# A change to a kernel

A Trainium2 kernel in raw Bass. Each change is traced through the code before it is run; then its result is given, and at the end why.

## The inputs

From the reference program:

~~~python
D_MODEL = 1024
BATCH = 1
SEQ = 256
DEPTH = 2
N_META = 16
N_A_LAYERS = DEPTH // 2
N_B_LAYERS = DEPTH - N_A_LAYERS
N_HEADS = 8
HEAD_DIM = D_MODEL // N_HEADS
N_KV_HEADS = 2
GROUP = N_HEADS // N_KV_HEADS
ROPE_THETA = 500000.0
IDX_HEADS = 4
IDX_DIM = 64
INDEX_TOPK = 256
Q_BLOCK = 128
PEER_HEADS = 8
PEER_QUERY_DIM = 256
PEER_HALF = PEER_QUERY_DIM // 2
N_KEYS = 128
N_EXPERTS = N_KEYS * N_KEYS
PEER_TOPK = 16
PEER_CHUNK = 128
RMS_EPS = 1e-6
A_Q = N_HEADS * HEAD_DIM
A_K = N_KV_HEADS * HEAD_DIM
A_V = N_KV_HEADS * HEAD_DIM
A_QI = IDX_HEADS * IDX_DIM
A_KI = IDX_DIM
A_WI = IDX_HEADS
A_COLS = A_Q + A_K + A_V + A_QI + A_KI + A_WI
A_SPLITS = [A_Q, A_Q + A_K, A_Q + A_K + A_V, A_Q + A_K + A_V + A_QI, A_Q + A_K + A_V + A_QI + A_KI]
kernel_name = "yoco_dsa_stickbreak_peer_meta"
_drawn_inputs = setup_inputs
def setup_inputs(seed: int = 0) -> dict:
    key = jax.random.key(seed)
    ks = jax.random.split(key, 20)
    f32 = jnp.float32
    hd = N_HEADS * HEAD_DIM
    def nrm(k, shape, scale):
        return jax.random.normal(k, shape, f32) * scale
    def gain(k, shape):
        return 1.0 + 0.02 * jax.random.normal(k, shape, f32)
    return {
        "x": nrm(ks[0], (BATCH, SEQ, D_MODEL), 1.0),
        "meta_tokens": nrm(ks[1], (N_META, D_MODEL), 1.0),
        "a_norm": gain(ks[2], (N_A_LAYERS, D_MODEL)),
        "a_w_in": nrm(ks[3], (N_A_LAYERS, D_MODEL, A_COLS), D_MODEL ** -0.5),
        "a_q_norm": gain(ks[4], (N_A_LAYERS, HEAD_DIM)),
        "a_k_norm": gain(ks[5], (N_A_LAYERS, HEAD_DIM)),
        "a_w_o": nrm(ks[6], (N_A_LAYERS, hd, D_MODEL), hd ** -0.5),
        "kv_norm": gain(ks[7], (D_MODEL,)),
        "kv_w": nrm(ks[8], (D_MODEL, 2 * N_KV_HEADS * HEAD_DIM), D_MODEL ** -0.5),
        "b_norm": gain(ks[9], (N_B_LAYERS, D_MODEL)),
        "b_w_q": nrm(ks[10], (N_B_LAYERS, D_MODEL, hd), D_MODEL ** -0.5),
        "b_w_o": nrm(ks[11], (N_B_LAYERS, hd, D_MODEL), hd ** -0.5),
        "ffn_norm": gain(ks[12], (DEPTH, D_MODEL)),
        "peer_w_q": nrm(ks[13], (DEPTH, D_MODEL, PEER_HEADS * PEER_QUERY_DIM), D_MODEL ** -0.5),
        "peer_subkeys": nrm(ks[14], (DEPTH, 2, N_KEYS, PEER_HALF), PEER_HALF ** -0.5),
        "peer_u": nrm(ks[15], (DEPTH, N_EXPERTS, D_MODEL), D_MODEL ** -0.5),
        "peer_v": nrm(ks[16], (DEPTH, N_EXPERTS, D_MODEL), 0.1),
    }
def setup_inputs(seed=0):
    import zlib
    import numpy as np
    out = dict(_drawn_inputs(seed))
    spreads = {}
    factors = {'a_q_norm': 8.0, 'a_k_norm': 8.0, 'kv_norm': 4.544, 'b_norm': 8.0, 'ffn_norm': 5.525}
    for name, (base, spread) in spreads.items():
        noise = np.random.default_rng([zlib.crc32(name.encode()), seed]).standard_normal(out[name].shape)
        drawn = base * np.exp(spread * noise) if base else spread * noise
        out[name] = __import__('jax').numpy.asarray(drawn.astype(out[name].dtype))
    for name, factor in factors.items():
        out[name] = (out[name] * factor).astype(out[name].dtype)
    return out
~~~

## The kernel

This version passes the check below. Parts that the changes do not touch are left out, as marked.

~~~python
from contextlib import ExitStack
import concourse.bass as bass
from concourse import mybir
F32 = mybir.dt.float32
U32 = mybir.dt.uint32
ALU = mybir.AluOpType
ACT = mybir.ActivationFunctionType
AX = mybir.AxisListType
P = 128
D = 1024
KC = D // P
META = 16
TILES = 3
NT = [META, P, P]
OFF = [0, META, META + P]
T = META + 2 * P
KEYS = [META, META + P, T]
# ... lines 18 to 21 left out
TOPK = 64
# ... lines 23 to 26 left out
SEL = 16
# ... lines 28 to 31 left out
NEG = -1.0e30
# ... lines 33 to 39 left out
XC = META + P
class Chain:
    def __init__(self, eng, sem):
        self.eng, self.sem, self.n = eng, sem, 0
# ... lines 44 to 48 left out
    def do(self, ins):
        self.mark(ins)
        self.need()
def build(nc, x, meta, a_norm, a_w_in, a_q_norm, a_k_norm, a_w_o, kv_norm, kv_w, b_norm, b_w_q, b_w_o,
          ffn_norm, peer_w_q, peer_subkeys, peer_u, peer_v, rope, out):
    u_rows = peer_u.rearrange("l e d -> (l e) d")
    v_rows = peer_v.rearrange("l e d -> (l e) d")
    with ExitStack() as ctx:
        def sb(name, cols, dt=F32, rows=P):
            return ctx.enter_context(nc.sbuf_tensor(name, [rows, cols], dt))
        def sem(name):
            return ctx.enter_context(nc.semaphore(name))
# ... lines 61 to 69 left out
        hx = hx_t[:, :].rearrange("p (i d) -> p i d", d=D)
        x1_t = sb("x_norm_T", KC * XC)
        xT = x1_t[:, :].rearrange("p (c n) -> p c n", n=XC)
# ... lines 73 to 82 left out
        dg_t = sb("diagonals", 16 * P)
# ... lines 84 to 92 left out
        q_t = [sb("q_T0", HEADS * META), sb("q_T1", HEADS * P), sb("q_T2", HEADS * P)]
# ... lines 94 to 97 left out
        o_t = [sb("heads_T0", HEADS * META), sb("heads_T", HEADS * P)]
        oT = [a[:, :].rearrange("p (h n) -> p h n", h=HEADS) for a in o_t]
        oT = [oT[0], oT[1], oT[1]]
        PJ = {1: s_t[:, 0:1920], 0: xr_t[:, 0:1920], 2: re_t[:, 256:2176]}
        PJ = {(i, part): a for i, a in PJ.items() for part in ("x", "k", "qa", "qb")}
        PJ[0, "q"], PJ[2, "q"], PJ[2, "k"] = xr_t[:, 0:Q_COLS], xr_t[:, 2 * D:2 * D + Q_COLS], s_t[:, D:D + 1280]
        PJ = {k: a.rearrange("p (b d) -> p b d", d=P) for k, a in PJ.items()}
# ... lines 105 to 117 left out
        BIAS0 = sb("bias_T0", META)
# ... lines 119 to 123 left out
        g_rows = xr_t[:, 2560:2688]
        gcol = sb("gain_columns", 40)
        sk_rows = xr_t[:, 2048:2560].rearrange("p (m d) -> p m d", d=P)
        skT_t = sb("subkeys_T", 4 * P)
        skT = skT_t[:, :].rearrange("p (m k) -> p m k", k=P)
        ident = sb("ident", P)
        ones = sb("ones", 1)
        iota16 = sb("iota16", SEL)
        XS = sb("select_tokens", P)
        XSEL = sb("tokens_of_rows", META)
# ... lines 134 to 140 left out
        pick = sb("pick", SEL, U32)
# ... lines 142 to 147 left out
        GE = sb("gate_exp", SEL)
# ... lines 149 to 161 left out
        m8 = sb("max8", 8)
        s_x = [sem(f"s_x{i}") for i in range(TILES)]
        s_small = sem("s_small")
        s_rope = sem("s_rope")
        s_win = [sem(f"s_win{c}") for c in range(8)]
        s_wb = [sem(f"s_wb{k}") for k in range(WB)]
        s_wbu = sem("s_wbu")
        s_wqu = sem("s_wqu")
        s_h0 = sem("s_h0")
        s_h0s = sem("s_h0s")
        s_h0S = sem("s_h0S")
# ... lines 173 to 178 stand in the diff
        s_ssq = sem("s_ssq")
        s_ms = sem("s_ms")
        s_root = sem("s_root")
        s_rstd = sem("s_rstd")
        s_xh = sem("s_xh")
        s_xhT = sem("s_xhT")
        s_xT = sem("s_xT")
        s_proj = sem("s_proj")
        s_pj = sem("s_pj")
        s_pjd = sem("s_pjd")
        s_hms = sem("s_hms")
# ... lines 190 to 232 left out
        PARTS = {p: n + 1 for n, p in enumerate(((1, "x"), (0, "x"), (0, "k"), (1, "k"), (1, "qa"), (1, "qb"),
                                                 (2, "x"), (2, "k"), (2, "q"), (0, "q")))}
        EVICTED = {p: n + 1 for n, p in enumerate(((1, "x"), (0, "x"), (1, "qa"), (1, "qb"), (2, "x"), (2, "q"), (0, "q")))}
        COPIED = {0: 1, 1: 2, 2: 3}
        NORMED = {p: n + 1 for n, p in enumerate(((0, "k"), (1, "k"), (1, "qa"), (1, "qb"), (2, "k"), (2, "q"), (0, "q")))}
        INDEXED = {1: 1, 0: 2, 2: 3}
        TURNED = {p: n + 1 for n, p in enumerate(("x", "k", (1, "qa"), (1, "qb"), (2, "x"), (2, "k"), (2, "q"), (0, "q")))}
        WITH_Q = {(1, "qa"): 1, (1, "qb"): 2, (2, "q"): 3, (0, "q"): 4}
# ... lines 241 to 245 left out
                 [("a_wo", m) for m in range(8)] + [("pq0", m) for m in range(16)] + \
                 ([("kv", m) for m in range(4)] + [("b_wq", m) for m in range(8)] +
                  [("b_wo", m) for m in range(8)] + [("pq1", m) for m in range(16)]) * 2
        EVENTS = {}
        for _l, _i in ((0, 1), (0, 2), (1, 1), (1, 2)):
            for _k, _m in ((("pq", 4),) if _l == 0 else (("kv", 2), ("bq", 2), ("pq", 4))):
                for _q in range(_m):
                    EVENTS[_l, _i, _k, _q] = len(EVENTS)
        SCORES = {}
        for _l, _i, _n in ((0, 1, 4), (0, 2, 4), (0, 0, 1), (1, 1, 4), (1, 2, 4)):
            for _q in range(_n):
# ... lines 257 to 263 stand in the diff
        def pv_bank(l, i, g):
            return 4 if (l, i) == (0, 1) else 3
        def logit_banks(l, i, g):
            n, keys = NT[i], KEYS[i]
            if (l, i) == (0, 1):
                return bank[:n, 2 - 2 * g:4 - 2 * g, :].rearrange("p b (t k) -> p (b t) k", k=256)[:, :, :keys]
            return bank[:n, 0:4, :keys]
        def weights_at(l, i, g):
            return XH[:, :].rearrange("p (j m) -> p j m", m=512) if (l, i, g) == (0, 1, 1) else PT
        def logits_at(l, i, g):
            return R4 if (l, i, g) == (0, 1, 1) else L
        PTD = {(0, 1): 0, (0, 2): 2, (1, 1): 4, (1, 2): 6}
        FIN = {(0, 1): 1, (0, 0): 2, (0, 2): 3, (1, 1): 4, (1, 2): 5}
        HEAD_RANGE = {"q": (0, 8), "qa": (0, 4), "qb": (4, 8), "k": (8, 10)}
        def first_block(l, i, kind):
            at = {"wo": 0, "pq": 8} if l == 0 else {"kv": 0, "bq": 4, "wo": 12, "pq": 20}
# ... lines 280 to 285 left out
        for _m in range(1, NG):
            for _p in range(ROUTE_STEPS):
                _at = (15 if _m == 2 else max(16 * (_m - 1) - 3, 0)) + _p
                ROUTE_AT.setdefault(divmod(_at, 16), []).append((_m, _p))
        ENDS = {7: (0, 1), 8: (0, 0), 16: (0, 2), 24: (1, 1), 32: (1, 2)}
        def half_work(l, i, g, slots):
            return [(k, name, l, i, g) for k, name in zip(slots, ("logits", "soft_a", "soft_b", "turn", "turned", "pv"))] + \
                ([(slots[2] + 1, "soft_c", l, i, g), (slots[2] + 2, "soft_d", l, i, g)] if l else [])
        def norm_work(k, kind, i):
            return [(k, "norm", kind, i), (k + 1, "xhT", kind, i), (k + 2, "xT", kind, i)]
        def blocks_work(name, what, blocks, slots):
# ... lines 297 to 303 stand in the diff
                     (17, "qk_a", 0, "q"), (17, "qk", 0, "q"), (19, "qk_b", 0, "q"), (20, "qkT", 0, "q"), (20, "qk_out", 0, "q")] +
                    blocks_work("pq", (0, 1), range(8, 12), (15, 17, 19, 21)) + [(23, "scores", 0, 1, 2)] +
                    half_work(0, 0, 0, (24, 24, 24, 25, 25, 26)) + half_work(0, 0, 1, (27, 27, 27, 28, 28, 29)) +
                    blocks_work("pq", (0, 1), range(12, 16), (24, 26, 28, 29)) + [(30, "scores", 0, 1, 3)] +
                    half_work(0, 2, 0, (31, 31, 33, 35, 37, 38)) + half_work(0, 2, 1, (40, 40, 42, 44, 46, 47)) +
                    blocks_work(*wo, range(0, 4), (48, 51, 53, 56)) + [(58, "res", 0, 2, 0)] +
                    blocks_work(*wo, range(4, 8), (59, 61, 64, 67)) + [(69, "res", 0, 2, 1)] +
                    norm_work(70, "f0", 0) + [(71, "xrow0"), (72, "xrow", 0, 0)] +
                    norm_work(72, "f0", 2) + [(74, "xrow", 0, 2)] +
                    blocks_work(*pq, range(16), (75, 77, 79, 81, 83, 84, 86, 88, 90, 92, 94, 96, 98, 100, 102, 104)) +
                    [(84, "scores", 0, 2, 0), (91, "scores", 0, 2, 1), (98, "scores", 0, 2, 2), (106, "scores", 0, 2, 3),
                     (106, "scores", 0, 0, 0)])
        def attention_b(i):
            wo, pq = ("wo", (1, i)), ("pq", (1, i))
            return ((norm_work(18, "b", 0) if i == 1 else []) + norm_work(20 if i == 1 else 19, "b", i) +
# ... lines 319 to 324 left out
                    blocks_work(*pq, range(16), (92, 94, 95, 97, 98, 100, 101, 103, 104, 106, 107, 109, 110, 112, 113, 115)) +
                    [(99, "scores", 1, i, 0), (105, "scores", 1, i, 1), (111, "scores", 1, i, 2), (117, "scores", 1, i, 3)])
        work = {}
        for first, steps in ((0, attention_a()), (9, attention_b(1)), (17, attention_b(2))):
            for slot, *what in steps:
                work.setdefault(GROUPS[first + slot // 16], []).append((slot % 16, *what))
        def gaps(steps, n, slot):
            for k, name, *what in work.get(GROUPS[n], ()):
                if k == slot and name in steps:
                    steps[name](*what)
        block = ctx.enter_context(nc.Block())
# ... lines 336 to 352 stand in the diff
                    sp.dma_start(qg[:, :], a_q_norm.broadcast_to([P, P])).then_inc(s_rope, 16)
                    sp.dma_start(kg[:, :], a_k_norm.broadcast_to([P, P])).then_inc(s_rope, 16)
                if part == "k":
                    sp.dma_start(hx[:, 2, :], x[0, P:2 * P, :]).then_inc(s_x[2], 16)
            sp.dma_start(grow[:, :], ffn_norm[0:1].broadcast_to([P, D])).then_inc(s_grow, 16)
            rows = {"a_wo": a_w_o[0], "b_wo": b_w_o[0], "pq0": peer_w_q[0], "pq1": peer_w_q[1], "kv": kv_w,
                    "b_wq": b_w_q[0]}
            rows = {k: w.rearrange("(c p) n -> p c n", p=P) for k, w in rows.items()}
            for b, (kind, m) in enumerate(STREAM):
                if b >= WB:
                    sp.wait_ge(s_wbu, b - WB + 1)
                if b == STEPS[1, 1]:
                    sp.wait_ge(s_xr, 3)
                    sp.dma_start(grow[:, :], ffn_norm[1:2].broadcast_to([P, D])).then_inc(s_grow, 16)
                at, cols = 2 * (m % 4), 512 * (m // 4)
                if STEPS[0, 1] + 8 <= b < STEPS[0, 1] + 12:
                    at, cols = 4 * (m % 2), 256 * (m // 2)
                    sp.dma_start(wb1[:, b % WB, :, :], rows[kind][:, at:at + 4, cols:cols + 256]).then_inc(s_wb[b % WB], 16)
                else:
                    sp.dma_start(wb[:, b % WB, :, :], rows[kind][:, at:at + 2, cols:cols + 512]).then_inc(s_wb[b % WB], 16)
            for i in (1, 2):
                sp.wait_ge(s_fin, FIN[1, i])
                sp.dma_start(out[0, (i - 1) * P:i * P, :], hx[:, i, :]).then_inc(s_out, 16)
            sp.wait_ge(s_out, 32)
# ... lines 377 to 392 stand in the diff
                               base=P + META, pattern=[[-1, T + 1]], channel_multiplier=1)
            pool.affine_select(out=BIAS0[:META, :], in_=BIAS0[:META, :], compare_op=ALU.is_ge,
                               fill=NEG, base=0, pattern=[[-1, META]], channel_multiplier=1).then_inc(s_const, 1)
            for h in range(HEADS):
                c.do(pool.affine_select(out=XSEL[:, :], in_=XSEL[:, :], compare_op=ALU.not_equal, fill=1.0,
                                        base=-META * h, pattern=[[-1, META]], channel_multiplier=1))
            pool.sem_inc(s_const, 1)
            def gather(table, ids, k, slot):
                pool.indirect_dma_start(
                    out=ring[:, slot, :], out_offset=None, in_=table,
                    in_offset=bass.IndirectOffsetOnAxis(ap=ids[:, k:k + 1], axis=0)).then_inc(s_ld[slot], 16)
# ... lines 404 to 426 left out
        def _(act):
            c = Chain(act, s_actc)
            A = act.activation
            def norm(kind, i):
# ... lines 431 to 435 left out
                if kind == "a":
                    act.wait_ge(s_x[i], 16)
                elif kind == "b":
                    act.wait_ge(s_fin, FIN[0, i])
                else:
                    act.wait_ge(s_res, WO_CHUNK[0 if kind == "f0" else 1, i or 2] + 2)
                A(XH[:n, :], hx[:n, i, :], ACT.Square, accum_out=SSQ[:n, k:k + 1]).then_inc(s_ssq, 1)
                act.wait_ge(s_ms, k + 1)
                A(RT[:n, k:k + 1], MS[:n, k:k + 1], ACT.Sqrt).then_inc(s_root, 1)
                act.wait_ge(s_rstd, k + 1)
                A(XH[:n, :], hx[:n, i, :], ACT.Copy, scale=RS[:n, k:k + 1]).then_inc(s_xh, 1)
# ... lines 447 to 452 stand in the diff
                    for h in range(8):
                        ins = A(JUNKQ[:n, h, :], src[:, h, :], ACT.Square, accum_out=own[:n, h:h + 1])
                elif part == "k":
                    A(pj[:n, 8:10, :], bank[:n, b, 0:256].rearrange("p (h d) -> p h d", d=P), ACT.Copy)
                    A(V[:n, i, :], bank[:n, b, 256:512], ACT.Copy).then_inc(s_pjd, 1)
                    return
                elif part != "x":
                    h0 = HEAD_RANGE[part][0]
                    A(pj[:n, h0:h0 + 4, :], bank[:n, b, :].rearrange("p (h d) -> p h d", d=P), ACT.Copy)
                    for h in range(4):
                        ins = A(JUNK[:n, h0 + h, :], bank[:n, b, P * h:P * h + P], ACT.Square, accum_out=hs[:n, h0 + h:h0 + h + 1])
                elif i == 0:
                    ins = A(pj[:n, 14, 0:64], bank[:n, b, 0:64], ACT.Copy)
                else:
                    A(pj[:n, 12:15, :].rearrange("p b d -> p (b d)")[:, 0:320], bank[:n, b, 0:320], ACT.Copy)
                    ins = A(WI[:n, i, :], bank[:n, b, 320:324], ACT.Copy)
                ins.then_inc(s_pj, 1)
            def qk(i, part):
# ... lines 471 to 473 left out
                A(own[:n, 20 + h0:20 + h1], own[:n, h0:h1], ACT.Sqrt).then_inc(s_hroot, 1)
            def qk_out(i, part):
                n, (h0, h1) = NT[i], HEAD_RANGE[part]
                act.wait_ge(s_qkT, TURNED[i, part])
                if part in ("qa", "qb"):
                    src = bank[:, 4 if part == "qa" else 5, :].rearrange("p (h n) -> p h n", n=n)
# ... lines 480 to 483 left out
            def select(i):
# ... lines 485 to 492 left out
            def soft(l, i, g):
# ... lines 494 to 499 left out
                else:
                    c.do(A(E4[:n, :, :keys], E4[:n, :, :keys], ACT.Exp, scale=-1.0))
                    A(E4[:n, :, :keys], E4[:n, :, :keys], ACT.Ln, bias=1.0).then_inc(s_e2, 1)
            def soft_d(l, i, g):
# ... lines 504 to 506 left out
            def turned(l, i, g):
# ... lines 508 to 510 left out
                if (l, i, g) == (0, 1, 0):
                    A(weights_at(l, i, g)[:META, 0, :GROUP * n], bank[:META, turn_bank(l, i, g, 0), :GROUP * n], ACT.Copy).then_inc(s_PTd, 1)
# ... lines 513 to 517 left out
            def pq(l, i, m):
                if m % 4 < 3:
                    return
                q, e, se = m // 4, EVENTS[l, i, "pq", m // 4], SCORES[l, i, m // 4]
                w = XC if (l, i) == (0, 2) else P
                b = 2 + 2 * (e % 2)
                act.wait_ge(s_wbu, first_block(l, i, "pq") + m + 1)
                if se:
                    act.wait_ge(s_s, se - 1)
                if (l, i, q) == (0, 1, 0):
                    A(QT[:, 0, 2:4, 0:P], bank[:, b + 1, 0:2 * P].rearrange("p (m n) -> p m n", n=P), ACT.Copy).then_inc(s_ev, 1)
                    return
                src = bank[:, b:b + 2, 0:2 * w].rearrange("p b (m n) -> p b m n", n=w)
                if w == XC:
                    A(QM[:, :, :].rearrange("p c (h t) -> p h c t", t=META)[:, 2 * q:2 * q + 2], src[:, :, :, 0:META], ACT.Copy)
                A(QT[:, q % 2, :, 0:w].rearrange("p (b m) n -> p b m n", b=2), src, ACT.Copy).then_inc(s_ev, 1)
# ... lines 534 to 549 left out
            def first_head():
                act.wait_ge(s_wbu, first_block(0, 1, "pq") + 2)
# ... lines 552 to 555 left out
            def kv(i, m):
                if m < 3:
                    return
                e = EVENTS[1, i, "kv", 0]
                act.wait_ge(s_wbu, first_block(1, i, "kv") + 4)
                a, w = (0, META + P) if i == 1 else (META + P, P)
                A(kT[:, :, a:a + w], bank[:, 2:4, :w], ACT.Copy).then_inc(s_ev, 1)
                if i == 1:
                    A(V[:META, 0, :], bank[:META, 5, 0:256], ACT.Copy)
                A(V[:, i, :], bank[:, 4, 0:256], ACT.Copy).then_inc(s_ev, 1)
            def bq(i, m):
                if m % 4 < 3:
                    return
                e = EVENTS[1, i, "bq", m // 4]
                act.wait_ge(s_wbu, first_block(1, i, "bq") + m + 1)
# ... lines 571 to 577 stand in the diff
            project(0, "x")
            norm("a", 2)
            qk(0, "k")
            select(1)
            qk(1, "k")
            project(1, "qa")
            qk(1, "qa")
            project(1, "qb")
            qk_out(1, "qa")
            qk(1, "qb")
            A(GE[:, 0:1], ones[:, 0:1], ACT.Exp)
            project(2, "x")
            qk_out(1, "qb")
# ... lines 591 to 596 left out
            select(2)
            norm("f0", 1)
            def gate_exp(m):
                act.wait_ge(s_best, m + 1)
                A(GE[:, :], best[:, :], ACT.Exp, bias=nb0[:, :], accum_out=GS[:, 0:1]).then_inc(s_gexp, 1)
# ... lines 602 to 606 left out
                A(GL[:, a], DOT[n % 2][:, a], ACT.Gelu).then_inc(s_gelu, 1)
            def diagonals(n, half):
                act.wait_ge(s_act, 2 * n + half + 1)
                w, own = (P, ident) if GROUPS[n][1] else (META, XSEL)
                for k in range(8 * half, 8 * half + 8):
                    if n and k % 4 == 0:
                        act.wait_ge(s_vused, 16 * (n - 1) + k + 4)
                    A(DG[:, k, :w], own[:, :], ACT.Copy, scale=AV[n % 2][:, k:k + 1]).then_inc(s_DG, 1)
            first_head()
            pq(0, 1, 3)
            project(2, "k")
# ... lines 618 to 623 stand in the diff
                if n == NG:
                    diagonals(n - 1, 1)
                    break
                for k in range(16):
                    if k == 8:
                        gelu(n, 0)
                    if k == 11:
                        diagonals(n, 0)
                    if n and k == 3:
                        diagonals(n - 1, 1)
                    gaps(gap, n, k)
# ... lines 635 to 638 left out
        def _(dve):
# ... lines 640 to 645 left out
            def inverse_root(dst, ms, root, tmp):
                c.do(dve.reciprocal(dst, root))
                c.do(tt(tmp, ms, dst, ALU.mult))
                c.do(tt(tmp, tmp, dst, ALU.mult))
                c.do(ts(tmp, tmp, -0.5, 1.5, ALU.mult, ALU.add))
                return tt(dst, dst, tmp, ALU.mult)
            def norm(kind, i):
# ... lines 653 to 657 left out
            def xt(kind, i):
                k, n = NORM[kind, i], NT[i]
                o = META if i else 0
                if kind == "a":
                    outs = [("a", xT if i == 1 else xT2)]
                elif kind == "b":
                    outs = [("kv", xT2)] + ([("b", xT)] if i else [])
                else:
                    outs = [(kind, xT)]
# ... lines 667 to 682 left out
            def rotate(view, i, hd, at, heads, tmp=TMP):
# ... lines 684 to 692 left out
                c.do(tt(t[3], a, sin, ALU.mult))
# ... lines 694 to 700 left out
            def index(i):
                n, pj, a = NT[i], PJ[i, "x"], 0 if i else 4
                dve.wait_ge(s_pj, EVICTED[i, "x"])
                heads = pj[:n, 12:15, :].rearrange("p b (t d) -> p (b t) d", d=64)
                c.do(rotate(heads[:, a:5, :], i, 8, 32, 5 - a, TMPX))
                dve.tensor_copy(pj[:n, 14, 64:128], pj[:n, 14, 0:64]).then_inc(s_ix, 1)
            def qk(i, part, half=0):
                n, p, pj = NT[i], NORMED[i, part], PJ[i, part]
# ... lines 709 to 712 left out
                else:
                    dve.wait_ge(s_pj, EVICTED[i, part])
                qk = pj[:n, h0:h1, :]
# ... lines 716 to 724 left out
                if part == "k":
                    sq = TMP[:n, :heads * P].rearrange("p (h d) -> p h d", d=P)
                    c.do(tt(sq, qk, qk, ALU.mult))
                    c.do(dve.reduce_sum(ms, sq, AX.X))
# ... lines 729 to 731 left out
                c.do(inverse_root(rs, ms, rt, tmp))
                c.do(tt(qk, qk, rs.unsqueeze(2).broadcast_to([n, heads, P]), ALU.mult))
                gain = kg if part == "k" else qg
                c.do(tt(qk, qk, gain[:n, :].unsqueeze(1).broadcast_to([n, heads, P]), ALU.mult))
                rotate(qk, i, 16, 0, heads).then_inc(s_roped, 1)
            def qk_a(i, part):
                qk(i, part, 1)
            def qk_b(i, part):
                qk(i, part, 2)
            def index_out(i):
# ... lines 742 to 744 left out
                if i == 1:
                    dve.tensor_copy(kiT[:, 0:META], bank[:, b, 384:400])
                dve.tensor_copy(kiT[:, OFF[i]:OFF[i] + P], bank[:, b, 256:384]).then_inc(s_qkd, 1)
            def k_out(i):
                dve.wait_ge(s_qkT, TURNED["k" if i == 1 else (2, "k")])
                b = 3 if i == 1 else 0
                if i == 1:
                    dve.tensor_copy(kT[:, :, 0:META], bank[:, b, 256:288].rearrange("p (h n) -> p h n", n=META))
                dve.tensor_copy(kT[:, :, OFF[i]:OFF[i] + P], bank[:, b, 0:256].rearrange("p (h n) -> p h n", n=P)).then_inc(s_qkd, 1)
            def later(i, strict):
                a = P + META - OFF[i] + strict
                return LATER[:NT[i], a:a + KEYS[i]]
            def select(i, rounds=range(TOPK // 8)):
                n, keys = NT[i], KEYS[i]
                if rounds[0] == 0:
                    dve.wait_ge(s_relu, i)
                    c.do(ts(SC[:n, :keys], R4[:n, 0, :keys], WI[:n, i, 0:1], None, ALU.mult))
                    for h in range(1, IDX_HEADS):
                        c.do(stt(SC[:n, :keys], R4[:n, h, :keys], WI[:n, i, h:h + 1], SC[:n, :keys], ALU.mult, ALU.add))
                    c.do(tt(SC[:n, :keys], SC[:n, :keys], later(i, 0), ALU.min))
                for r in rounds:
                    src, dst = (SC, WK) if r % 2 == 0 else (WK, SC)
                    c.do(dve.max(m8[:n, :], src[:n, :keys]))
                    c.do(dve.match_replace(dst[:n, :keys], m8[:n, :], src[:n, :keys], TAKEN))
                if rounds[-1] == TOPK // 8 - 1:
                    c.do(ts(BIAS[:n, :keys], SC[:n, :keys], TAKEN_BELOW, NEG, ALU.is_gt, ALU.mult))
                    c.do(tt(BIAS[:n, :keys], BIAS[:n, :keys], later(i, 0), ALU.min))
# ... lines 772 to 779 left out
            def soft_a(l, i, g):
# ... lines 781 to 784 left out
                if l == 0:
# ... lines 786 to 789 left out
                    c.do(dve.reduce_max(red[:n, r:r + 4], z, AX.X))
# ... lines 791 to 795 left out
            def soft_b(l, i, g):
# ... lines 797 to 800 left out
                if l == 0:
                    c.do(dve.reduce_sum(red[:n, r + 4:r + 8], z, AX.X))
                    c.do(dve.reciprocal(red[:n, r + 8:r + 12], red[:n, r + 4:r + 8]))
# ... lines 804 to 806 left out
                c.do(stt(e, z, 0.0, e, ALU.max, ALU.add))
                mask = later(i, 1).unsqueeze(1).broadcast_to([n, GROUP, keys])
                c.mark(stt(e, mask, 0.0, e, ALU.is_gt, ALU.mult))
            def soft_c(l, i, g):
                n, keys = NT[i], KEYS[i]
                c.need()
                for h in range(GROUP):
                    ins = dve.tensor_tensor_scan(C4[:n, h, 0:keys][:, ::-1], ones[:n, :].broadcast_to([n, keys]),
                                                 E4[:n, h, 0:keys][:, ::-1], 0.0, ALU.mult, ALU.add)
                c.mark(ins)
            def soft_d(l, i, g):
                n, keys = NT[i], KEYS[i]
                z, cs = logits_at(l, i, g)[:n, :, :keys], C4[:n, :, :keys]
                mask = later(i, 1).unsqueeze(1).broadcast_to([n, GROUP, keys])
                c.need()
                c.do(tt(z, z, cs, ALU.subtract))
                tt(z, z, mask, ALU.min).then_inc(s_e3, 1)
            def res(l, i, m):
                q = WO_CHUNK[l, i] + m
                dve.wait_ge(s_wo, q + 1)
                d = slice(512 * m, 512 * m + 512)
# ... lines 828 to 834 stand in the diff
                norm("a", i)
                xt("a", i)
            dve.wait_ge(s_rope, 64)
            index(1)
            index(0)
            norm("a", 2)
# ... lines 841 to 846 stand in the diff
            xt("a", 2)
            qk(1, "qa")
            k_out(1)
            qk(1, "qb")
            for g in range(2):
                soft_a(0, 1, g)
                soft_b(0, 1, g)
            index(2)
            turned(0, 1, 1)
            index_out(2)
            select(2, range(0, 4))
            res(0, 1, 0)
            res(0, 1, 1)
            xt("f0", 1)
            norm("f0", 1)
            xrow(0, 1)
            def route(m, p):
# ... lines 864 to 892 left out
                elif p == 4:
                    c.do(dve.max(best[:, 0:8], cand[:, :]))
                    dve.max_index(pick[:, 0:8], best[:, 0:8], cand[:, :])
                    c.mark(dve.match_replace(cand2[:, :], best[:, 0:8], cand[:, :], TAKEN))
                elif p == 5:
                    c.do(dve.max(best[:, 8:16], cand2[:, :]))
                    dve.max_index(pick[:, 8:16], best[:, 8:16], cand2[:, :])
                    ts(nb0[:, :], best[:, 0:1], -1.0, None, ALU.mult).then_inc(s_best, 1)
                elif p == 6:
                    dve.wait_ge(s_best, m + 1)
                    ts(pick_a[:, 0:16], pick[:, :], 4, None, ALU.logical_shift_right)
                    ts(pick_a[:, 16:32], pick[:, :], 15, None, ALU.bitwise_and)
                    c.do(dve.tensor_copy(top_f[:, :], top_i[:, :]))
                    c.mark(dve.tensor_copy(pick_f[:, :], pick_a[:, :]))
                elif p == 7:
                    oh = OH[:, :].rearrange("p (k a) -> p k a", a=16)
                    c.do(tt(oh, pick_f[:, :].unsqueeze(2).broadcast_to([P, 32, 16]),
# ... lines 910 to 914 left out
                else:
                    c.do(dve.reduce_sum(id_f[:, 0:32], OH[:, :].rearrange("p (k a) -> p k a", a=16), AX.X))
                    c.do(stt(id_f[:, 32:48], id_f[:, 0:16], float(NKEYS), id_f[:, 16:32], ALU.mult, ALU.add))
# ... lines 918 to 921 left out
                    c.do(dve.reciprocal(GS[:, 1:2], GS[:, 0:1]))
                    c.do(ts(GA[m % 4][:, :], GE[:, :], GS[:, 1:2], None, ALU.mult))
            def weigh(n, half):
                a = slice(8 * half, 8 * half + 8)
                dve.wait_ge(s_gelu, 2 * n + half + 1)
                if n >= 2:
                    dve.wait_ge(s_DG, 16 * (n - 2) + 8 * half + 8)
                tt(AV[n % 2][:, a], GL[:, a], GA[n % 4][:, a], ALU.mult).then_inc(s_act, 1)
            def fin(n):
                l, i = ENDS[n]
                dve.wait_ge(s_vused, 16 * n + 16 - (len(TAIL) if n == NG - 1 else 0))
                tt(hx[:NT[i], i, :], hx[:NT[i], i, :], bank[:NT[i], 6:8, :].rearrange("p b n -> p (b n)"), ALU.add).then_inc(s_fin, 1)
# ... lines 934 to 940 stand in the diff
                    slot = k % RING
                    dve.wait_ge(s_ld[slot], 16 * (2 * n + k // RING + 1))
                    if 16 * n + k:
                        dve.wait_ge(s_dots, 16 * n + k)
                    stt(ring[:, slot, :], ring[:, slot, :], 1.0, x_row, ALU.mult, ALU.mult,
                        accum_out=DOT[n % 2][:, k:k + 1]).then_inc(s_dots, 1)
                    if n and k == 2:
                        weigh(n - 1, 1)
                    if k == 10:
                        weigh(n, 0)
                    if k == 14 and n - 1 in ENDS:
                        fin(n - 1)
                    gaps(gap, n, k)
                    for m, p in ROUTE_AT.get((n, k), ()):
                        route(m, p)
            weigh(NG - 1, 1)
            dve.wait_ge(s_act, 2 * NG)
            for k in TAIL:
                slot = RING + k % RING
                dve.wait_ge(s_ld[slot], 16 * (2 * NG - 2 + k // RING + 1))
                c.do(stt(hx[:, 2, :], ring[:, slot, :], AV[(NG - 1) % 2][:, k:k + 1], hx[:, 2, :], ALU.mult, ALU.add))
            fin(NG - 1)
        @block.tensor
        def _(pe):
# ... lines 965 to 971 stand in the diff
                ins = put(bank[:, 1, P * m:P * m + P], sk_rows[:, m, :])
            ins.then_inc(s_tr, 1)
            def xht(kind, i):
                k, n = NORM[kind, i], NT[i]
                src = XH[:n, :]
                if (kind, i) == ("f0", 1):
                    src = hx[:n, i, :]
                else:
                    pe.wait_ge(s_xh, k + 1)
                for hf in range(2):
                    if (kind, i) == ("f0", 1):
# ... lines 983 to 989 left out
            def project(i, part, chunks=range(KC)):
                n, b = NT[i], PBANK[i, part]
                src, o = (xT, META) if i == 1 else (xT2, META if i else 0)
                if chunks[0] == 0:
                    pe.wait_ge(s_xT, XTC[NORM["a", i]])
                    if (i, part) == (1, "k"):
                        pe.wait_ge(s_qkd, KEPT["x"])
                    elif part in ("qa", "qb"):
                        pe.wait_ge(s_relu, 1)
                    elif (i, part) == (2, "x"):
                        pe.wait_ge(s_pj, EVICTED[0, "x"])
                    elif (i, part) == (2, "k"):
                        pe.wait_ge(s_pj, EVICTED[2, "x"])
                    elif (i, part) == (2, "q"):
# ... lines 1004 to 1010 stand in the diff
                    cols = [(0, 512), (512, 1024)] if part == "q" else [(1792, 1856)] if (i, part) == (0, "x") else [PCOLS[part]]
                    for m, (a, z) in enumerate(cols):
                        w = w_q[:, cc, a:z] if a < Q_COLS else w_r[:, cc, a - Q_COLS:z - Q_COLS]
                        ins = mm(bank[:n, b + m, :z - a], src[:, cc, o:o + n], w, start=cc == 0, stop=cc == KC - 1)
                    if (i, part) == (0, "q") and cc < KC - 1:
                        ins.then_inc(s_wqu, 1)
                if chunks[-1] == KC - 1:
                    ins.then_inc(s_proj, 1)
            def index_t(i):
                pe.wait_ge(s_ix, INDEXED[0 if i == 1 else 2])
                b = 2 if i == 1 else 6
# ... lines 1022 to 1025 left out
                if i == 1:
                    ins = put(bank[:, b, 384:400], PJ[0, "x"][:META, 14, :])
                ins.then_inc(s_qkT, 1)
            def k_t(i):
                pe.wait_ge(s_roped, NORMED[i, "k"])
                b = 3 if i == 1 else 0
                pe.wait_ge(s_pj, EVICTED[i, "x"])
                if i == 2:
                    pe.wait_ge(s_S, 1)
                for m in range(2):
                    ins = put(bank[:, b, P * m:P * m + P], PJ[i, "k"][:, 8 + m, :])
                    if i == 1:
                        a = 256 + META * m
                        ins = put(bank[:, b, a:a + META], PJ[0, "k"][:META, 8 + m, :])
                ins.then_inc(s_qkT, 1)
            def qk_t(i, part):
                n, pj, (h0, h1) = NT[i], PJ[i, part], HEAD_RANGE[part]
# ... lines 1043 to 1050 left out
                b = {"q": 0, "qa": 4, "qb": 5}[part]
                for h in range(h0, h1):
                    a = (h - h0) * n
                    ins = put(bank[:, b + a // 512, a % 512:a % 512 + n], pj[:n, h, :])
                ins.then_inc(s_qkT, 1)
            def select(i):
# ... lines 1057 to 1063 left out
            def logits(l, i, g):
                n, keys = NT[i], KEYS[i]
                if (l, i) == (0, 1):
                    pe.wait_ge(s_qk, WITH_Q[1, "qb" if g else "qa"])
# ... lines 1068 to 1070 left out
                    else:
                        pe.wait_ge(s_pj, EVICTED[1, "qb"])
                elif l == 0 and g == 0:
                    pe.wait_ge(s_S, 4 if i else 3)
                if l == 1 and g == 0:
                    pe.wait_ge(s_ev, EVENTS[1, i, "bq", 1] + 1)
# ... lines 1077 to 1106 left out
            def two_banks(e):
                if e >= 2:
                    pe.wait_ge(s_ev, e - 1)
                return 2 + 2 * (e % 2)
            def wo(l, i, m):
# ... lines 1112 to 1120 left out
                for k in range(2):
                    h = 2 * (m % 4) + k
                    ins = mm(bank[:, 3 + 2 * hf, :], oT[i][:, h, :], w[:, k, :], start=h == 0, stop=h == HEADS - 1)
                    if (l, i) == (0, 2):
                        ins = mm(bank[:META, 4, :], oT[0][:, h, :], w[:, k, :], start=h == 0, stop=h == HEADS - 1)
                ins.then_inc(s_wbu, 1)
                if m % 4 == 3:
                    pe.wait_ge(s_wbu, b + 1)
                    pe.sem_inc(s_wo, 1)
            def pq(l, i, m):
                o, w = (0, META + P) if (l, i) == (0, 2) else (META, P)
                b, e = first_block(l, i, "pq") + m, EVENTS[l, i, "pq", m // 4]
# ... lines 1133 to 1138 stand in the diff
                    for k in range(4):
                        cc = 4 * (m % 2) + k
                        for q in range(2):
                            ins = mm(bank[:, to + m // 2, P * q:P * q + P], wb1[:, b % WB, k, P * q:P * q + P], xT[:, cc, o:o + w],
                                     start=cc == 0 and q == 0, stop=cc == KC - 1, skip_group_check=True)
                    ins.then_inc(s_wbu, 1)
                    return
                for k in range(2):
                    cc = 2 * (m % 4) + k
                    for q in range(4):
                        a = w * (q % 2)
                        ins = mm(bank[:, to + q // 2, a:a + w], ws[:, k, P * q:P * q + P], xT[:, cc, o:o + w],
                                 start=cc == 0 and q % 2 == 0, stop=cc == KC - 1, skip_group_check=True)
                ins.then_inc(s_wbu, 1)
            def scores(l, i, q):
# ... lines 1154 to 1158 left out
                pe.wait_ge(s_ev, EVENTS[l, i or 2, "pq", q if i else 3] + 1)
                for k in range(2 if se == 0 else 0, 4 if i else 2):
                    qs = QM[:, k, :] if i == 0 else QT[:, q % 2, k, :][:, META:XC] if (l, i) == (0, 2) else QT[:, q % 2, k, 0:P]
# ... lines 1162 to 1168 left out
            def xrow0():
                pe.wait_ge(s_xh, NORM["f0", 0] + 1)
                for m in range(2):
                    ins = mm(bank[:, m, :], XS[:META, :], XH[:META, 512 * m:512 * m + 512], start=True, stop=True)
                ins.then_inc(s_xr0, 1)
            def kv(i, m):
                b, e = first_block(1, i, "kv") + m, EVENTS[1, i, "kv", 0]
# ... lines 1176 to 1179 left out
                o, w = (0, META + P) if i == 1 else (META, P)
                ws = weights(b)
                for k in range(2):
# ... lines 1183 to 1186 left out
                    ins = mm(bank[:, 4, 0:256], xT2[:, cc, META:META + P], ws[:, k, 256:512], start=first, stop=last)
                    if i == 1:
                        ins = mm(bank[:META, 5, 0:256], xT2[:, cc, 0:META], ws[:, k, 256:512], start=first, stop=last)
                ins.then_inc(s_wbu, 1)
            def bq(i, m):
                b, e = first_block(1, i, "bq") + m, EVENTS[1, i, "bq", m // 4]
                to = two_banks(e) if m % 4 == 0 else 2 + 2 * (e % 2)
                ws = weights(b)
                for k in range(2):
                    cc = 2 * (m % 4) + k
                    for h in range(4):
                        ins = mm(bank[:, to, P * h:P * h + P], ws[:, k, P * h:P * h + P], xT[:, cc, META:META + P],
                                 start=cc == 0 and h == 0, stop=cc == KC - 1, skip_group_check=True)
                ins.then_inc(s_wbu, 1)
            gap = {"xhT": xht, "qkT": qk_t, "logits": logits, "turn": turn, "pv": pv, "wo": wo,
                   "pq": pq, "scores": scores, "xrow0": xrow0, "kv": kv, "bq": bq}
# ... lines 1203 to 1210 left out
            select(1)
            project(1, "k")
            project(1, "qa")
            xht("a", 2)
            project(1, "qb", range(0, 4))
            k_t(1)
            project(1, "qb", range(4, 8))
            qk_t(1, "qa")
# ... lines 1219 to 1221 left out
            qk_t(1, "qb")
# ... lines 1223 to 1235 left out
            select(2)
# ... lines 1237 to 1240 left out
            for m in range(3):
                pq(0, 1, m)
            first_scores()
            pq(0, 1, 3)
            project(2, "k", range(6, 8))
            scores(0, 1, 0)
            project(2, "q")
            k_t(2)
            project(0, "q")
            def v_sum(n, k):
                l, i, j = GROUPS[n]
                w, slot = (P if i else META), RING + k % RING
# ... lines 1253 to 1259 stand in the diff
                pe.wait_ge(s_ld[slot], 16 * (2 * n + k // RING + 1))
                first = k == 0 and (n == 0 or n - 1 in ENDS)
                for m in range(2):
# ... lines 1263 to 1268 stand in the diff
                if s < 16 * NG:
                    gaps(gap, s // 16, s % 16)
_INS = ["x", "meta_tokens", "a_norm", "a_w_in", "a_q_norm", "a_k_norm", "a_w_o", "kv_norm", "kv_w", "b_norm",
        "b_w_q", "b_w_o", "ffn_norm", "peer_w_q", "peer_subkeys", "peer_u", "peer_v"]
def _rope_table():
    import numpy as np
    pos = np.arange(T, dtype=np.float32)
    cols = []
    for r in (32, 16):
        inv = np.float32(500000.0) ** (-np.arange(r // 2, dtype=np.float32) * np.float32(2.0) / np.float32(r))
# ... lines 1279 to 1296 left out
~~~

## The check

Each version is built for the chip and then run in the instruction-level simulator with its race detector on. The run must end, and the outputs must be finite and agree with the reference within bounds. A version can fail by a data race, a semaphore race, a deadlock, NaN or inf, wrong values, a read of memory that it has not written, or a refusal by the build. The simulator fills memory that was never written with NaN and refuses most reads of bytes that still belong to an earlier tile.

## Change 1, to the kernel above

~~~diff
--- before.py
+++ after.py
@@ -173,6 +173,8 @@
         s_ev = sem("s_ev")
         s_grow = sem("s_grow")
         s_const = sem("s_const")
+        s_ones = sem("s_ones")
+        s_ident = sem("s_ident")
         s_constp = sem("s_constp")
         s_tr = sem("s_tr")
         s_setup = sem("s_setup")
@@ -257,7 +259,7 @@
                 SCORES[_l, _i, _q] = len(SCORES)
         WO_CHUNK = {(0, 1): 0, (0, 2): 2, (1, 1): 4, (1, 2): 6}
         PBANK = {(1, "x"): 3, (0, "x"): 7, (0, "k"): 6, (1, "k"): 2, (1, "qa"): 0, (1, "qb"): 1, (2, "x"): 7, (2, "k"): 7,
-                 (2, "q"): 6, (0, "q"): 6}
+                 (2, "q"): 6, (0, "q"): 2}
         PCOLS = {"x": (1536, A_COLS), "k": (1024, 1536), "qa": (0, 512), "qb": (512, 1024)}
         def turn_bank(l, i, g, j):
             return 2 - 2 * g + j if (l, i) == (0, 1) else (0, 4, 5)[j]
@@ -297,7 +299,7 @@
             return [(k, name, *what, m) for m, k in zip(blocks, slots, strict=True)]
         def attention_a():
             wo, pq = ("wo", (0, 2)), ("pq", (0, 2))
-            return ([(2, "pj", 2, "q"), (9, "pj", 0, "q")] +
+            return ([(2, "pj", 2, "q"), (4, "k_out", 2), (9, "pj", 0, "q")] +
                     [(k, "pick", 2, range(r, r + 1)) for k, r in zip((9, 10, 11, 12), range(4, 8))] +
                     blocks_work("pq", (0, 1), range(4, 8), (10, 11, 12, 13)) + [(14, "scores", 0, 1, 1)] +
                     [(15, "qk_a", 2, "q"), (15, "qk", 2, "q"), (17, "qk_b", 2, "q"), (18, "qkT", 2, "q"), (18, "qk_out", 2, "q"),
@@ -336,17 +338,21 @@
         @block.sync
         def _(sp):
             sp.dma_start(hx[:, 1, :], x[0, 0:P, :]).then_inc(s_x[1], 16)
-            sp.dma_start(hx[:META, 0, :], meta).then_inc(s_x[0], 16)
-            for n, g in enumerate((a_norm[0], kv_norm, b_norm[0], ffn_norm[0], ffn_norm[1])):
-                sp.dma_start(g_rows[8 * n:8 * n + 8, :], g.rearrange("(c p) -> c p", p=P)).then_inc(s_small, 16)
-            sp.dma_start(sk_rows, peer_subkeys.rearrange("l c k d -> k (l c) d")).then_inc(s_small, 16)
             w_rows = a_w_in[0].rearrange("(c p) n -> p c n", p=P)
-            for k, part in enumerate(("x", "k", "qa", "qb")):
+            def w_in(k, part):
                 a, z = PCOLS[part]
                 for hf in range(2):
                     c = slice(4 * hf, 4 * hf + 4)
                     w = w_q[:, c, a:z] if a < Q_COLS else w_r[:, c, a - Q_COLS:z - Q_COLS]
                     sp.dma_start(w, w_rows[:, c, a:z]).then_inc(s_win[2 * k + hf], 16)
+            w_in(0, "x")
+            for n, g in enumerate((a_norm[0], kv_norm, b_norm[0], ffn_norm[0], ffn_norm[1])):
+                sp.dma_start(g_rows[8 * n:8 * n + 8, :], g.rearrange("(c p) -> c p", p=P)).then_inc(s_small, 16)
+            sp.dma_start(sk_rows, peer_subkeys.rearrange("l c k d -> k (l c) d")).then_inc(s_small, 16)
+            sp.dma_start(hx[:META, 0, :], meta).then_inc(s_x[0], 16)
+            for k, part in enumerate(("x", "k", "qa", "qb")):
+                if k:
+                    w_in(k, part)
                 if part == "x":
                     sp.dma_start(RO[:META, 0, :], rope[0:META, :]).then_inc(s_rope, 16)
                     sp.dma_start(RO[:, 1:3, :], rope[META:T, :].rearrange("(i p) c -> p i c", p=P)).then_inc(s_rope, 16)
@@ -377,16 +383,17 @@
         @block.gpsimd
         def _(pool):
             c = Chain(pool, s_constp)
-            pool.memset(ident[:, :], 0.0)
+            pool.memset(ones[:, :], 1.0).then_inc(s_ones, 1)
+            c.do(pool.memset(ident[:, :], 0.0))
+            pool.affine_select(out=ident[:, :], in_=ident[:, :], compare_op=ALU.not_equal, fill=1.0, base=0,
+                               pattern=[[-1, P]], channel_multiplier=1).then_inc(s_ident, 1)
             pool.memset(XSEL[:, :], 0.0)
-            pool.memset(ones[:, :], 1.0)
             pool.memset(l_t[:, :], 0.0)
             pool.memset(BIAS0[:, :], 0.0)
             pool.memset(LATER[:, :], -MASKED)
             c.do(pool.iota(iota16[:, :], pattern=[[1, SEL]], base=0, channel_multiplier=0,
                            allow_small_or_imprecise_dtypes=True))
-            c.do(pool.affine_select(out=ident[:, :], in_=ident[:, :], compare_op=ALU.not_equal, fill=1.0, base=0,
-                                    pattern=[[-1, P]], channel_multiplier=1))
+            pool.wait_ge(s_ident, 1)
             pool.tensor_copy(XS[:GT, :].rearrange("p (h t) -> p h t", t=GT),
                              ident[:GT, :GT].unsqueeze(1).broadcast_to([GT, HEADS, GT]))
             pool.affine_select(out=LATER[:, :], in_=LATER[:, :], compare_op=ALU.is_ge, fill=MASKED,
@@ -447,6 +454,8 @@
             def project(i, part):
                 n, b, pj = NT[i], PBANK[i, part], PJ[i, part]
                 act.wait_ge(s_proj, PARTS[i, part])
+                if (i, part) == (0, "q"):
+                    act.wait_ge(s_pj, EVICTED[2, "q"])
                 if part == "q":
                     src, own = bank[:n, b:b + 2, :].rearrange("p b (h d) -> p (b h) d", d=P), hs if i else hs0
                     A(pj[:n, 0:8, :], src, ACT.Copy)
@@ -571,7 +580,8 @@
                 A(qT[i][:, m - 3:m + 1, :], bank[:, 2 + 2 * (e % 2), :].rearrange("p (h n) -> p h n", n=P), ACT.Copy).then_inc(s_ev, 1)
             gap = {"norm": norm, "qk": qk, "qk_out": qk_out, "soft_a": soft, "soft_d": soft_d, "turned": turned,
                    "pv": pv, "pq": pq, "scores": scores, "kv": kv, "bq": bq, "pj": project}
-            act.wait_ge(s_const, 2)
+            act.wait_ge(s_ones, 1)
+            A(GE[:, 0:1], ones[:, 0:1], ACT.Sqrt)
             norm("a", 1)
             norm("a", 0)
             project(1, "x")
@@ -618,6 +628,7 @@
             scores(0, 1, 0)
             gate_exp(0)
             qk(2, "k")
+            act.wait_ge(s_const, 2)
             for n in range(NG + 1):
                 if n:
                     gelu(n - 1, 1)
@@ -828,7 +839,7 @@
                 if (l, i) == (0, 2):
                     tt(hx[:META, 0, d], hx[:META, 0, d], bank[:META, 4, :], ALU.add)
                 tt(hx[:, i, d], hx[:, i, d], bank[:, 3 + 2 * m, :], ALU.add).then_inc(s_res, 1)
-            gap = {"norm": norm, "xT": xt, "qk_a": qk_a, "qk_b": qk_b, "pick": select, "soft_a": soft_a, "soft_b": soft_b, "soft_c": soft_c, "soft_d": soft_d,
+            gap = {"norm": norm, "xT": xt, "qk_a": qk_a, "qk_b": qk_b, "pick": select, "k_out": k_out, "soft_a": soft_a, "soft_b": soft_b, "soft_c": soft_c, "soft_d": soft_d,
                    "turned": turned, "res": res,
                    "xrow": xrow}
             for i in (1, 0):
@@ -841,6 +852,7 @@
             index_out(1)
             project(0)
             qk(0, "k")
+            dve.wait_ge(s_const, 2)
             select(1)
             project(1)
             qk(1, "k")
@@ -934,7 +946,6 @@
             for p in range(ROUTE_STEPS):
                 route(0, p)
             qk(2, "k")
-            k_out(2)
             for n in range(NG):
                 x_row = XR[:, GROUPS[n][1], :]
                 for k in range(16):
@@ -965,7 +976,7 @@
             mm = pe.matmul
             def put(dst, src):
                 return pe.transpose(dst, src, ident[:src.shape[0], :src.shape[0]])
-            pe.wait_ge(s_const, 2)
+            pe.wait_ge(s_ident, 1)
             pe.wait_ge(s_small, 96)
             put(bank[:, 0, 0:40], g_rows[:40, :])
             for m in range(4):
@@ -1004,7 +1015,7 @@
                         pe.wait_ge(s_relu, 2)
                         pe.wait_ge(s_pjd, COPIED[2])
                     elif (i, part) == (0, "q"):
-                        pe.wait_ge(s_pj, EVICTED[2, "q"])
+                        pe.wait_ge(s_ev, EVENTS[0, 1, "pq", 0] + 1)
                 for cc in chunks:
                     if cc % 4 == 0 and (i, part) in ((1, "x"), (0, "k"), (1, "qa"), (1, "qb")):
                         pe.wait_ge(s_win[2 * ("x", "k", "qa", "qb").index(part) + cc // 4], 16)
@@ -1133,6 +1144,8 @@
                 if m == 0:
                     pe.wait_ge(s_xT, XTC[NORM[("f0", "f1")[l], i]])
                     pe.wait_ge(s_relu, 2)
+                if (l, i, m) == (0, 1, 8):
+                    pe.wait_ge(s_pj, EVICTED[0, "q"])
                 to = two_banks(e) if m % 4 == 0 else 2 + 2 * (e % 2)
                 ws = weights(b)
                 if (l, i) == (0, 1) and m < 4:
@@ -1253,7 +1266,7 @@
                 if n == NG - 1 and k in TAIL:
                     return
                 if k == 0 and n == 0:
-                    pe.wait_ge(s_pj, EVICTED[0, "q"])
+                    pe.wait_ge(s_pj, EVICTED[2, "q"])
                 elif k == 0 and n - 1 in ENDS:
                     pe.wait_ge(s_fin, FIN[l, i] - 1)
                 pe.wait_ge(s_DG, 16 * n + k + 1)
@@ -1263,6 +1276,7 @@
                     ins = mm(bank[:w, 6 + m, :], DG[:, k, :w], ring[:, slot, 512 * m:512 * m + 512],
                              start=first, stop=k == (14 if n == NG - 1 else 15) and n in ENDS)
                 ins.then_inc(s_vused, 1)
+            pe.wait_ge(s_const, 2)
             for s in range(16 * NG + LAG):
                 if s >= LAG:
                     v_sum((s - LAG) // 16, (s - LAG) % 16)
~~~

### Trace

1. Hunks, in diff order.
 - New semaphores `s_ones` and `s_ident`.
 - `PBANK[0,"q"]` goes from 6 to 2, so `b:b + 2` covers banks 2 and 3, not 6 and 7.
 - `(4, "k_out", 2)` enters the work list at group 0, slot 4.
 - The sync queue issues the two "x" weight DMAs before the gains and sub-keys, with `meta` after those.
 - Pool makes `ones` and `ident` first, each with its own semaphore; a wait on `s_ident` stands before the `XS` copy.
 - ACT `project(0,"q")` gains a wait on `s_pj`.
 - ACT starts on `s_ones`, runs a Sqrt into `GE[:, 0:1]`, and waits for `s_const` only before its main loop.
 - The DVE gap table gains `k_out`; DVE waits for `s_const` before `select(1)`; the old `k_out(2)` call goes.
 - PE starts on `s_ident`; `project(0,"q")` waits on `s_ev`; `pq(0,1,8)` waits on `s_pj`; `v_sum` waits for an earlier `s_pj` value; PE waits for `s_const` before its main loop.

2. Pool order. `ones` raises `s_ones` to 1. `c.do(pool.memset(ident...))` marks `s_constp` and waits, then the select on `ident` raises `s_ident`. The memsets of `XSEL`, `l_t`, `BIAS0` and `LATER` follow, then the chained iota and `pool.wait_ge(s_ident, 1)`, then `XS` from `ident`. GpSimd cores are not held to program order against each other, so a cross-partition reader would need a wait. `XS` has one on its producer, and the selects on `LATER`, `BIAS0` and `XSEL` stand behind the wait of the chained iota, which is issued after their memsets. Each new semaphore has one increment; `s_const` still ends at 2.

3. Is every constant made before its first reader? PE's early `put` calls read `ident`, closed by `pe.wait_ge(s_ident, 1)`. ACT's Sqrt reads `ones`, closed by `act.wait_ge(s_ones, 1)`; the later Exp of `ones` is covered too. DVE's first printed use of `LATER` is `select(1)`, directly after its new wait. ACT's `diagonals` read `ident` and `XSEL` after its new wait. PE's `xrow0` reads `XS` at slot 71, after PE's. DVE's `iota16` users and the scan over `ones` lie after DVE's wait.

4. The memset of `l_t` needs separate care, because PE, ACT and DVE formerly reached nothing before `s_const` 2. `L` is first touched by `soft_a(0, 1, 0)` on DVE, after the new wait, with ACT `soft` behind it. Could another view of `l_t` be touched sooner, such as `JUNK` in ACT `project(1,"qa")` or `TMP` in DVE `qk(0,"k")`? The definitions of those views are left out, so this cannot be settled; no printed line places them in `l_t`.

5. ACT's Sqrt writes `GE[:, 0:1]`, later overwritten by the Exp and by `gate_exp`. All are ACT instructions, and that queue is strict FIFO. In between, `norm("a", 1)` issues a Square that raises `s_ssq` and then waits for `s_ms`. The DVE reader of `GE` works behind `gate_exp`. The value of Sqrt(1) is finite and is never used.

6. Sync queue. `s_small` still gets six DMAs of 16, and PE waits for 96. `s_rope` gets the two RO loads and the two gains, 64, as DVE waits. For k = 0 `if k` skips `w_in`, already issued with `2 * 0 + hf`; k = 1..3 fill `s_win[2..7]`. No `s_win` is filled twice, and `s_x[0]` gets its 16. The waits ask for full totals, so order among these DMAs does not matter.

7. Banks 2 and 3 for `project(0,"q")`: who held them last? `pq(0,1,0..3)` has event 0, so its banks are 2 and 3. ACT runs `first_head()` and then `pq(0, 1, 3)`, whose `then_inc(s_ev, 1)` brings `s_ev` to 1. PE waits `EVENTS[0, 1, "pq", 0] + 1` = 1. ACT being FIFO, `first_head` has finished as well. PE's `scores(0, 1, 0)` already asks for that value, so the wait adds no cycle. Each bank gets its own `start=cc == 0`, so clearing bits there hurts no open group.

8. Who writes banks 2 and 3 next? `pq(0,1,4..7)`, event 1, goes to banks 4 and 5 at slots 10 to 13. `pq(0,1,8)`, event 2, goes back to 2 and 3 at slot 15. It now waits `EVICTED[0, "q"]` = 7. ACT raises `s_pj` to 7 at slot 9, after its last Square over bank 3. ACT needs `s_proj` 10 for that, which PE gave before its loop. No cycle. `pv_bank` 3 and `wo` 3 come later, at group slots past 15.

9. ACT's `act.wait_ge(s_pj, EVICTED[2, "q"])` asks for 6, raised by its own slot 2 work, earlier in its queue. It can always be met.

10. Banks 6 and 7. `v_sum` at n = 0, k = 0 starts a group there and now waits for 6. The last earlier user is `project(2,"q")`, read out by ACT at slot 2 with that very increment. Since (0,"q") left these banks, the value 7 is no longer needed. `project(2,"k")` used bank 7 and is closed by `s_pjd`, `COPIED[2]`, before `project(2,"q")`.

11. `k_out(2)` at slot 4. It waits for `TURNED[2,"k"]` = 6, which PE's `k_t(2)` raises before the loop, so DVE cannot hang. It stays the last listed `s_qkd` increment, after `index_out(2)`. It reads bank 0; can PE overwrite bank 0 first? Between `k_t(2)` and slot 10 PE issues only `project(0,"q")` in banks 2 and 3.

12. The next candidate is `scores(0,1,1)` at slot 14; its bank is in left-out lines. Suppose it is bank 0. PE waits for `s_ev` 2, raised by ACT's `pq(0,1,7)` at slot 13. Before that, at k = 11, ACT runs `diagonals(0, 0)`, which waits for `s_act` 1. DVE raises it in `weigh(0, 0)` at k = 10, behind `k_out(2)` in its FIFO. The chain orders the read before the write. The (2,"q") turn into bank 0 at slot 18 is later still.

13. Does a reader of `kT` for tile 2 come too early? The first is `logits(0, 2, 0)` at slot 31, whose printed wait is `s_S` 4, from `scores(0, 1, 3)` at slot 30, past the same chain. DVE's table has the `k_out` key; the other engines' tables lack it and skip the entry.

14. Forecast: no fault is found on printed lines. The riskiest new access is `project(0,"q")` in banks 2 and 3, closed by `s_ev` 1 before it and `EVICTED[0, "q"]` after it. What remains is an unseen alias of `l_t` touched before `s_const`, which would show as a data race. The version is expected to pass.

Verdict before the run: it passes the check (chance of passing: 76 in 100).

### Result

The version passed the check. It also gave the right result on a Trainium2 chip.

## Why change 1 passed

A near version failed with a data race:

~~~text
RaceCondition: Single-core race (core 0)
WRITE(diagonals) without proper synchronization with prior op WRITE(diagonals) which is Activation instruction #55, but this WRITE is only synchronized with Activation instructions through #53.
Prior Instruction I-4722 : ACT Activation out=[dt.float32@diagonals_set+1024:[[2048, 128], [1, 128]], dt.float32@head_sums_set:[[40, 128], [1, 1]]] in=[dt.float32@banks_set+3072:[[4096, 128], [1, 128]], 0, 1, 0] func=ActivationFunctionType.Square 
[cut]
~~~

From that version to this one:

~~~diff
--- before.py
+++ after.py
@@ -455,4 +455,6 @@
                 n, b, pj = NT[i], PBANK[i, part], PJ[i, part]
                 act.wait_ge(s_proj, PARTS[i, part])
+                if (i, part) == (0, "q"):
+                    act.wait_ge(s_pj, EVICTED[2, "q"])
                 if part == "q":
                     src, own = bank[:n, b:b + 2, :].rearrange("p b (h d) -> p (b h) d", d=P), hs if i else hs0
~~~

The easiest break was the scratch that both query projections share on ACT. `project(2, "q")` and `project(0, "q")` each write `JUNKQ[:n, h, :]` with Squares. Before the change, PE waited `pe.wait_ge(s_pj, EVICTED[2, "q"])`, value 6, ahead of the (0, "q") matmuls, and ACT then waited for their `s_proj` value 10; that chain put the first Squares before the second ones. The change has PE wait on `s_ev` instead, so the chain is gone. The added `act.wait_ge(s_pj, EVICTED[2, "q"])` restores it directly.

The near version lacks exactly that wait. Its message names a prior Square into `diagonals_set+1024` from `banks_set+3072`; 3072 / 512 = 6, the first bank of (2, "q"), so it is head 0 of that projection and `JUNKQ` lies in that buffer. The later write is cut; likely the (0, "q") Square, the next writer of `JUNKQ`.

The rule comes from the message: ACT's program order does not order two of its writes to the same bytes; a wait or an explicit drain must. The Trainium skill calls ScalarE's queue strict FIFO but says that AWS's compiler treats a same-engine read-after-write as needing a semaphore, and does not rule on two writes. No printed line reads `JUNKQ`; harm on a chip without the wait: not run.

The trace in hindsight. Steps 7 to 10 close the bank moves rightly. Step 9 shows only that the added ACT wait "can always be met"; it does not say what the wait protects, the two projections' writes to `JUNKQ`, so the riskiest spot was missed although `JUNKQ[:n, h, :]` stands in `project`. Step 5 names "strict FIFO" for two ACT writes to `GE`, an argument the near version's message shows the checker does not take alone; the `s_ssq` to `s_ms` round trip that it also names is what orders the Sqrt before the later writes. Step 4 left the views of `l_t` open and step 12 assumed bank 0; step 7 rests partly on the left-out `first_head`. The pass settles the `l_t` doubt for the check; bank 0 stays a guess.

To carry over. When a cross-engine wait is swapped for another, list every buffer the old chain ordered, scratch outputs of one engine's consecutive calls included: this race detector wants a wait or an explicit drain between two ACT writes to the same bytes.
